# A change to a kernel

A Trainium2 kernel in raw Bass. Each change is traced through the code before it is run; then its result is given, and at the end why.

## The inputs

From the reference program:

~~~python
D_MODEL = 1024
BATCH = 1
SEQ = 256
DEPTH = 2
GRID_W = 64
CTX_LEN = 256
HEAD_DIM = 64
BLK = 128
WINDOW = 128
ROPE_THETA = 10000.0
EPS = 1e-6
NEG = -1e30
N_HEADS_A = 8
N_KV_A = 2
GROUP_A = N_HEADS_A // N_KV_A
N_HEADS_B = 8
N_KV_B = 2
GROUP_B = N_HEADS_B // N_KV_B
QA_W = N_HEADS_A * HEAD_DIM
KVA_W = N_KV_A * HEAD_DIM
QB_W = N_HEADS_B * HEAD_DIM
KVB_W = N_KV_B * HEAD_DIM
IN_AB = QA_W + 2 * KVA_W + QB_W + 2 * KVB_W
AB_SPLITS = (QA_W, QA_W + KVA_W, QA_W + 2 * KVA_W, QA_W + 2 * KVA_W + QB_W, QA_W + 2 * KVA_W + QB_W + KVB_W)
MIX_AB = QA_W + QB_W
N_HEADS_C = 8
DV_C = 2 * HEAD_DIM
IN_C = 3 * N_HEADS_C * DV_C
MIX_C = N_HEADS_C * DV_C
N_GROUPS = 4
EXPERTS_PER_GROUP = 8
N_EXPERTS = N_GROUPS * EXPERTS_PER_GROUP
TOP_K = 2
D_EXPERT = 512
N_EVEN = (DEPTH + 1) // 2
N_ODD = DEPTH // 2
NSA_HEADS = 8
NSA_KV_GROUPS = 2
NSA_HEAD_DIM = 64
NSA_BRANCHES = 3
CMP_BLOCK = 32
CMP_STRIDE = 16
CMP_HIDDEN = 256
SEL_BLOCK = 64
N_SELECT = 16
N_LOCAL = 2
MLA_HEADS = 8
def setup_inputs(seed=0):
    out = dict(first_inputs(seed))
    for name, value in second_inputs(seed + 1).items():
        if name != "x":
            out[name + "_2"] = value
    return out
def setup_inputs(seed=0):
    import zlib
    import numpy as np
    out = dict(_drawn_inputs(seed))
    spreads = {}
    factors = {'norm_mix': 3.235,
     'qn_a': 8.0,
     'kn_a': 8.0,
     'sink_a': 8.0,
     'qn_b': 8.0,
     'kn_b': 8.0,
     'qn_c': 6.568,
     'kn_c': 6.87,
     'lam_c': 2.722,
     'b_group': 5.61,
     'b_expert': 8.0,
     'cmp_pos_k_2': 7.8,
     'mla_q_norm_2': 8.0,
     'mla_kv_norm_2': 3.194,
     'nsa_out_norm_2': 4.353,
     'mla_out_norm_2': 4.192,
     'mlp_norm_2': 2.843}
    for name, (base, spread) in spreads.items():
        noise = np.random.default_rng([zlib.crc32(name.encode()), seed]).standard_normal(out[name].shape)
        drawn = base * np.exp(spread * noise) if base else spread * noise
        out[name] = __import__('jax').numpy.asarray(drawn.astype(out[name].dtype))
    for name, factor in factors.items():
        out[name] = (out[name] * factor).astype(out[name].dtype)
    return out
~~~

## The kernel

This version passes the check below. Parts that the changes do not touch are left out, as marked.

~~~python
from contextlib import ExitStack, contextmanager
import numpy as np
import concourse.bass as bass
from concourse import mybir
P = 128
D = 1024
KB = D // P
DEPTH = 2
SEQ = 256
CTX = 256
TOK = SEQ + CTX
HD = 64
NEG = -1e30
EPS = 1e-6
GROUPS, PER_GROUP, EXPERTS = 4, 8, 32
ROUTES = GROUPS + EXPERTS
SLOTS = 64
PAIRS = EXPERTS // 2
DFF = 4096
MOD_BLOCKS = 6 * D // 512
SCALE = HD ** -0.5
MLA_D = 96
MLA_SCALE = MLA_D ** -0.5
LAM_INIT = 0.8 - 0.6 * float(np.exp(-0.3))
IN2 = 1720
IN2_PAD = 2048
# ... lines 27 to 33 stand in the diff
ENTRY = 16
NOBODY = 1e6
PARAMS = [
    ("c", 2 * KB), ("norm_mix", 2 * KB), ("b_mod", 2 * 6 * KB), ("norm_ffn", 2 * KB), ("head_gain", 6 * HD), ("sink", 8), ("lam", 4 * HD),
    ("subln", 1), ("w_route", 2 * KB * ROUTES), ("b_route", 2 * ROUTES), ("attn_norm", 2 * KB), ("q_norm", 4),
    ("kv_norm", 2), ("mix_norm", 2 * KB), ("mlp_norm", 2 * KB), ("pos_k", 32), ("pos_v", 32),
    ("cmp_w2k", 2 * 2 * 128), ("cmp_w2v", 2 * 2 * 64),
]
CONSTS = [
    ("ident", 128), ("cos_ax", 128), ("sin_ax", 128), ("cos_a", 128), ("sin_a", 128), ("cos_b", 64), ("sin_b", 64),
    ("window", 512), ("causal", 128), ("cmp_add", 32), ("cmp_keep", 32), ("before", 128), ("ones", 128),
    ("slot", P), ("rank_e", EXPERTS), ("rank_g", GROUPS), ("fold", 2), ("block_diag", 8),
    ("row_base", EXPERTS), ("token", 4), ("spill", 1),
]
def offsets(spec):
    at, out = 0, {}
# ... lines 50 to 53 left out
def constants():
# ... lines 55 to 79 left out
    c["rank_e"] = np.broadcast_to(EXPERTS - np.arange(EXPERTS), (P, EXPERTS))
# ... lines 81 to 83 left out
    e = np.arange(EXPERTS)
    c["row_base"] = np.broadcast_to(SLOTS * PAIRS * (e % 2) + e // 2, (P, EXPERTS))
    c["token"] = P * np.arange(4)[None] + part[:, None]
    c["spill"] = EXPERTS * SLOTS + part[:, None]
    return np.concatenate([c[n].astype(np.float32).reshape(P, w) for n, w in CONSTS], 1)
class Slots:
    def __init__(self):
        self.places, self.at, self.count, self.user = EARLY_PLACES, 0, 0, {}
    def resize(self, size):
        self.places, self.at = list(range(size)), 0
    def take(self):
        slot = self.places[self.at % len(self.places)]
        before = self.user.get(slot)
        self.user[slot] = self.count
# ... lines 98 to 100 left out
class Tally:
    def __init__(self, sem, unit=1):
        self.sem, self.unit, self.n, self.laps = sem, unit, 0, []
# ... lines 104 to 115 left out
def laps(eng, trips, per):
    with eng.Fori(0, trips) as i:
        start = {t: t.n for t in per}
        for t, m in per.items():
            t.laps.append((i, m))
        yield i
        for t, m in per.items():
            assert t.n - start[t] == m, (t.sem, t.n - start[t], m)
            t.laps.pop()
    for t, m in per.items():
        t.n = start[t] + m * trips
def build(nc, t):
# ... lines 128 to 132 left out
    with ctx:
        def sb(name, shape, dt=f32):
            return ctx.enter_context(nc.sbuf_tensor(name, shape, dt))
        def sem(name):
            return ctx.enter_context(nc.semaphore(name))
        par, con = sb("par", [P, par_w]), sb("con", [P, con_w])
        ring = sb("ring", [P, RING, CHUNK])
        X = sb("X", [P, 4, D])
        hT = sb("hT", [P, KB, TOK])
        gate = sb("gate", [P, 2, 2, D])
        rows = sb("rows", [P, 4, D])
        arena = sb("arena", [P, 18432])
        psum = ctx.enter_context(nc.psum_tensor("psum", [P, 8, 512], f32))
        def pa(name, at=0, width=None):
            o, w = par_at[name]
            return par[:, o + at:o + at + (width or w - at)]
        def co(name, at=0, width=None):
# ... lines 150 to 155 left out
        h_rows = [nc.dram_tensor(f"h_rows{l}", (TOK // (l + 1), D), f32).ap() for l in range(DEPTH)]
        slot_table = [nc.dram_tensor(f"slot_table{l}", (EXPERTS * SLOTS + P, ENTRY), f32).ap() for l in range(DEPTH)]
# ... lines 158 to 160 left out
        slot_index = sb("slot_index", [P, PAIRS], i32)
# ... lines 162 to 194 left out
        TMP = rows[:, 3, 512:1024]
        xn = arena[:, 0:4096].rearrange("p (t n) -> p t n", t=4)
        xn_of = [arena[:, o:o + 2048].rearrange("p (t n) -> p t n", t=2) for o in (8192, 2048)]
        hrow = arena[:, 0:4096].rearrange("p (t n) -> p t n", t=4)
        facc = arena[:, 4096:8192].rearrange("p (t n) -> p t n", t=4)
# ... lines 200 to 207 stand in the diff
        siluG, act_ = arena[:, 12800:13312], arena[:, 13312:13824]
        act_by_quarter = act_.rearrange("p (f q) -> p q f", f=4)
        actT = arena[:, 13824:14336].rearrange("p (f n) -> p f n", f=4)
        ySlot = arena[:, 14336:15360]
        yLate = hT[:, 4:6, :].rearrange("p a n -> p (a n)")
        shareLate = hT[:, 6, :].rearrange("p (t n) -> p t n", t=4)
        route = arena[:, 15360:18432].rearrange("p (a t e) -> p a t e", a=16, t=4)
        counted = arena[:, 15360 + 14 * 192:15360 + 15 * 192 + 48].rearrange("p (t e) -> p t e", e=48)
        mark = sb("mark", [P, 2])
# ... lines 217 to 230 left out
        spare = gate[:, :, :, :].rearrange("p a b n -> p (a b n)")
# ... lines 232 to 242 left out
        half_sums = [x.rearrange("p a n -> p (a n)").rearrange("p (s n) -> p s n", s=4)
                     for x in (rows[:, 0:2, :], rows[:, 2:4, :], hT[:, 0:4, :], hT[:, 4:8, :])]
# ... lines 245 to 247 left out
        x_slots = [hT[:, 2 * b:2 * b + 2, :].rearrange("p a n -> p (a n)") for b in range(2)]
        def slot_at(i):
            if i < RING:
                return ring[:, i, :]
            if i < 8:
                return rows[:, 2 * (i - RING):2 * (i - RING) + 2, :].rearrange("p a n -> p (a n)")
            if i < 10:
# ... lines 255 to 265 stand in the diff
        v_step, a_step, p_step = sem("v_step"), sem("a_step"), sem("p_step")
        c_ready, mod_row = sem("c_ready"), sem("mod_row")
        x_tile = sem("x_tile")
        x_ready, ss_ready, rs_done, xn_ready, gain_ready = (sem(n) for n in ("x_ready", "ss_ready", "rs_done", "xn_ready", "gain_ready"))
        hs_ready, hs_done, rows_ready = sem("hs_ready"), sem("hs_done"), sem("rows_ready")
        att_s, att_m, att_e, att_t, att_tv, att_ta, att_pv, att_o = (
            sem(n) for n in ("att_s", "att_m", "att_e", "att_t", "att_tv", "att_ta", "att_pv", "att_o"))
        ab_scored, ab_biased, ab_exp, ab_inverse, ab_spread, ab_copied, ab_turned, ab_tv, ab_ta, ab_pv, ab_out = (
            sem("ab_" + n) for n in ("scored", "biased", "exp", "inverse", "spread", "copied", "turned", "tv", "ta", "pv", "out"))
        c_scored, c_biased, c_exp, c_mixed, c_turned, c_ta, c_pv, c_out = (
            sem("c_" + n) for n in ("scored", "biased", "exp", "mixed", "turned", "ta", "pv", "out"))
        routed, exp_ready, chosen, pick_ready, sil_ready = (
            sem(n) for n in ("routed", "exp_ready", "chosen", "pick_ready", "sil_ready"))
# ... lines 279 to 284 stand in the diff
        gate_columns, gate_turned, gate_taken, gate_stored, gate_in = (
            sem("gate_" + n) for n in ("columns", "turned", "taken", "stored", "in"))
        kv_turned = sem("kv_turned")
        half_in, half_ready, half_used, relu_done, sums_ready = (sem(n) for n in ("half_in", "half_ready", "half_used", "relu_done", "sums_ready"))
        o_turned, o_taken, mix_ready, mix_done = (sem(n) for n in ("o_turned", "o_taken", "mix_ready", "mix_done"))
        rounds_ready = sem("rounds_ready")
        late = [{n: sem(f"late_{n}{l}") for n in ("loaded", "free", "product", "v", "a", "step", "round", "added")} for l in range(2)]
# ... lines 292 to 301 left out
        def steps_ab():
            out = []
            for tile in (2, 3, 0, 1):
                nk = 512 if tile >= 2 else 256
                wide = 512 // nk
                for kind in range(2):
                    for j in range(4 // wide):
                        out.append(dict(tile=tile, nk=nk, wide=wide, kind=kind, pair=j * wide, kv=2 * kind + j * wide // 2,
                                        first=j == 0, last=j == 4 // wide - 1, unit=len(out), head=2 * j * wide))
            unit = -1
            for g in out:
                unit += g["first"]
# ... lines 314 to 319 left out
        def groups_2():
            out = []
            for m in (0, 1):
# ... lines 323 to 327 left out
                out.append(dict(nk=16, heads=parted, mask=(0, co("cmp_add", at=16 * m, width=16)), sink=None, dv=HD, scale=SCALE,
                                scores=[(q[h], half(kC, h)[:, h // 4, :]) for h in parted], pv_all=vBD, parted=True,
                                gate=(m, 0), keep=co("cmp_keep", at=16 * m, width=1), out=oA[:, m, 0:512], first=True))
                for kind in ("sel", "win", "mla"):
                    w = 0 if kind == "sel" else 1
                    for h0 in range(0, 8, 1024 // nk):
                        hs = list(range(h0, h0 + 1024 // nk))[:8]
                        g = dict(nk=nk, heads=hs, mask=(P * m, co("causal")), sink=None, dv=HD)
                        if kind != "mla":
                            hs = hs[0::2] + hs[1::2]
                            g.update(heads=hs, parted=True)
                        if kind == "mla":
                            g.update(scale=MLA_SCALE, out=oA[:, m, 512 + HD * h0:512 + HD * (hs[-1] + 1)],
# ... lines 341 to 363 left out
        def _(pool):
# ... lines 365 to 387 left out
            def pads2():
                pool.wait_ge(x_ready, 4)
# ... lines 390 to 418 left out
            def dispatch(l):
# ... lines 420 to 422 left out
                for n in range(2 * nt):
                    at = bass.IndirectOffsetOnAxis(ap=x_index[:, n:n + 1], axis=0)
                    pool.indirect_dma_start(slot_table[l], at, x_value[:, n, :], None).then_inc(x_scattered, 16)
                pool.wait_ge(h_stored, 16 * l + 16)
                pool.wait_ge(slots_ready, l + 1)
                for pair in range(1, PAIRS):
                    slots = x_slots[pair % 2]
                    pool.wait_ge(x_turned, PAIRS * l + max(1, pair - 1))
                    pool.memset(slots, 0.0).then_inc(p_step, 1)
                    pool.wait_ge(p_step, step.next())
                    at = bass.IndirectOffsetOnAxis(ap=slot_index[:, pair:pair + 1], axis=0)
                    pool.indirect_dma_start(slots, None, h_rows[l], at, bounds_check=P * nt - 1, oob_is_err=False).then_inc(x_fetched[pair % 2], 16)
# ... lines 435 to 461 left out
        def _(act):
            c_w = par_at["c"][1]
            act.dma_start(par[:, 0:c_w], t["params"][:, 0:c_w]).then_inc(c_in, 16)
            act.dma_start(par[:, c_w:FIRST_PARAMS], t["params"][:, c_w:FIRST_PARAMS]).then_inc(first_in, 16)
# ... lines 466 to 470 left out
            def so_far(sem):
                return own.setdefault(sem.name, Tally(sem)).next()
# ... lines 473 to 498 left out
            def final_squares():
                for m in range(2):
                    act.wait_ge(x_tile, tile_in.next())
                    act.activation(arena[:, D * m:D * m + D], X[:, 2 + m, :], ACT.Square, accum_out=sumsq[:, 0, m:m + 1]).then_inc(ss_ready, 1)
# ... lines 503 to 544 left out
            def project2(l):
# ... lines 546 to 553 left out
                def query_T(m):
                    act.wait_ge(mm_a, jobs.next())
                    act.activation(qT2[:, :, P * m:P * m + P], next_bank().rearrange("p (h n) -> p h n", h=4), ACT.Copy).then_inc(a_free, 1)
                def up_T(dst, m):
                    for j in range(2):
                        act.wait_ge(mm_a, jobs.next())
                        bank = next_bank()
                        act.activation(dst[0:MLA_D, 4 * j:4 * j + 4, P * m:P * m + P],
                                       bank[0:MLA_D, :].rearrange("p (h n) -> p h n", h=4), ACT.Copy).then_inc(a_free, 1)
                def keys_T(which, m):
                    act.wait_ge(mm_a, jobs.next())
                    act.activation(kSD[:, which, :, P * m:P * m + P], next_bank()[:, 0:256].rearrange("p (g n) -> p g n", g=2), ACT.Copy).then_inc(a_free, 1)
                def compressed_T(m):
# ... lines 567 to 570 left out
                    act.activation(dst[64:128], src[64:128, :, :, 1], ACT.Copy).then_inc(a_free, 1)
                    act.activation(mark[:, 1:2], par[:, 0:1], ACT.Copy).then_inc(kv_turned, 1)
# ... lines 573 to 588 left out
                act.wait_ge(used, chunks.next(4))
# ... lines 590 to 594 left out
            def mlp():
                for c in range(8):
# ... lines 597 to 603 left out
                    act.activation(mark[:, 1:2], par[:, 0:1], ACT.Copy).then_inc(relu_done, 1)
# ... lines 605 to 617 left out
            def heads_c():
                for c in range(4):
                    for tile in range(4) if c >= 2 else (2, 3):
# ... lines 621 to 624 left out
                        if c < 2:
                            cols = slice(P * (tile - 2), P * (tile - 2) + P)
                            act.activation(qC[:, 4 * c:4 * c + 4, cols], bank, ACT.Copy).then_inc(a_free, 1)
                            act.wait_ge(a_free, so_far(a_free))
                        else:
                            act.activation(kT[:, 4 * c - 8:4 * c - 4, P * tile:P * tile + P], bank, ACT.Copy).then_inc(a_free, 1)
                            act.wait_ge(a_free, so_far(a_free))
            def attention(groups):
# ... lines 633 to 645 left out
                for n in range(len(groups)):
                    act.wait_ge(att_t, turned.next())
                    if width(groups[n]) == 1024:
                        act.activation(probsT[:, (turned.n - 1) % 2, 512:1024], psum[:, 5, :], ACT.Copy).then_inc(att_ta, 1)
                        act.wait_ge(att_ta, so_far(att_ta))
                    else:
                        act.activation(mark[:, 1:2], par[:, 0:1], ACT.Copy).then_inc(att_ta, 1)
# ... lines 653 to 655 left out
            def attention_ab():
# ... lines 657 to 667 left out
                def evac(n):
                    if AB_STEPS[n]["nk"] == 512:
                        act.wait_ge(ab_turned, n + 1)
                        act.activation(probsT[:, n % 2, 512:1024], psum[:, 5, :], ACT.Copy).then_inc(ab_ta, 1)
                def spread(g):
# ... lines 673 to 675 left out
                    act.activation(inv_rows, psum[:, 7, :], ACT.Copy).then_inc(ab_copied, 1)
# ... lines 677 to 688 left out
            def attention_c():
# ... lines 690 to 696 left out
                def result(n):
                    tile, h = C_STEPS[n]
                    act.wait_ge(c_pv, n + 1)
                    act.activation(oA[:, tile, P * h:P * h + P], psum[:, 6 + n % 2, 0:P], ACT.Copy, scale=rden[:, n % 4, 0:1]).then_inc(c_out, 1)
# ... lines 701 to 703 left out
                for n in range(len(C_STEPS)):
                    act.wait_ge(c_turned, n + 1)
                    act.activation(probsT[:, n % 2, 0:512], psum[:, 4 + n % 2, :], ACT.Copy).then_inc(c_ta, 1)
# ... lines 707 to 715 left out
            def outputs_T(nt, gains=None):
                for k in range(1, KB, 2):
# ... lines 718 to 720 left out
                    act.activation(hT[:, k, 0:P * nt], bank[:, 0:P * nt], ACT.Copy, scale=scale).then_inc(a_free, 1)
                    act.wait_ge(a_free, so_far(a_free))
            def moe(l):
# ... lines 724 to 744 left out
                for tile in range(nt):
                    for h in range(2):
                        act.wait_ge(mm_a, jobs.next())
                        bank = next_bank()
                        act.activation(hrow[:, tile, :].rearrange("p (k q) -> p q k", k=KB)[:, 64 * h:64 * h + 64, :],
                                       bank.rearrange("p (q k) -> p q k", k=KB), ACT.Copy).then_inc(a_free, 1)
# ... lines 751 to 753 left out
                act.activation(mark[:, 1:2], par[:, 0:1], ACT.Copy).then_inc(hrow_ready, 1)
                def gathered(b):
                    for h in range(2):
                        act.wait_ge(mm_a, jobs.next())
                        act.activation(xgT[:, b, 4 * h:4 * h + 4, :], psum[:, 5 + h, :].rearrange("p (k n) -> p k n", k=4),
# ... lines 759 to 764 stand in the diff
                    act.activation(siluG, psum[:, 4, :], ACT.Silu).then_inc(sil_ready, 1)
                    act.wait_ge(sil_ready, so_far(sil_ready))
                    if more:
                        gathered(1 - b)
                    chunks.n += 8
                act.wait_ge(rounds_ready, l + 1)
                count = act.value_load(late_rounds[0:1, 0:1], min_val=0, max_val=nt)
                pair(0)
                with laps(act, PAIRS // 2 - 1, {jobs: 4, chunks: 24, own[sil_ready.name]: 2, own[a_free.name]: 4}):
                    for b in (1, 0):
                        pair(b)
                pair(1, more=False)
# ... lines 777 to 779 left out
                with act.If(count > 0):
                    with laps(act, nt, {product: 5 * EXPERTS, mine: 3 * EXPERTS}):
                        with laps(act, EXPERTS, {product: 5, mine: 3}):
                            act.wait_ge(s["product"], product.next())
                            act.activation(xgT[:, 0], psum[:, 5:7, :].rearrange("p a (k n) -> p (a k) n", k=4), ACT.Copy).then_inc(s["a"], 1)
# ... lines 785 to 789 left out
                            act.activation(yLate[:, 0:512], psum[:, 7, :], ACT.Copy).then_inc(s["a"], 1)
# ... lines 791 to 824 left out
        def _(dve):
# ... lines 826 to 831 left out
            def so_far(sem):
                return own.setdefault(sem.name, Tally(sem)).next()
# ... lines 834 to 857 left out
            def mod_rows(c, at=0, n=2):
                for x in range(c, c + n):
                    dve.wait_ge(used, chunks.next(2))
# ... lines 861 to 863 left out
                    dve.memset(mark[:, 0:1], 0.0).then_inc(mod_row, 1)
# ... lines 865 to 877 left out
            def take_gates(l, w):
                n = 2 * l + w
                dve.memset(mark[:, 0:1], 0.0).then_inc(gate_columns, 1)
# ... lines 881 to 884 left out
                dve.memset(mark[:, 0:1], 0.0).then_inc(gate_taken, 1)
                dve.wait_ge(gate_taken, n + 1)
            def scaled_rows(nt):
                dve.wait_ge(rs_done, norms_done.next())
                for m in range(nt):
                    dve.tensor_scalar(xn[:, m, :], X[:, 4 - nt + m, :], rstd[:, 0, m:m + 1], None, ALU.mult).then_inc(xn_ready, 1)
# ... lines 891 to 903 left out
            def scaled_half(r):
                dve.wait_ge(rs_done, norms_done.next())
                for m in (2 * r, 2 * r + 1):
                    dve.tensor_scalar(xn_of[r][:, m - 2 * r, :], X[:, m, :], rstd[:, 0, m:m + 1], None, ALU.mult).then_inc(xn_ready, 1)
# ... lines 908 to 948 left out
            def heads_ab():
                for j in range(12):
# ... lines 951 to 956 left out
                    if tile == 3:
                        dve.wait_ge(used, chunks.next(2))
# ... lines 959 to 1211 left out
            def outputs_T(nt, blocks):
                for k in blocks:
                    dve.wait_ge(mm_v, jobs.next())
                    bank = next_bank()
                    dve.tensor_scalar(hT[:, k, 0:P * nt], bank[:, 0:P * nt], sub8[:, 0:1], None, ALU.mult).then_inc(v_free, 1)
                    dve.wait_ge(v_free, so_far(v_free))
            def add_output(which, tiles):
                dve.wait_ge(gate_in, 16 if len(tiles) == 4 else 48)
                for c in range(2):
# ... lines 1221 to 1226 left out
                    for tile in tiles:
                        if tile == 3:
                            dve.wait_ge(used, chunks.next(2))
# ... lines 1230 to 1232 left out
                        dve.tensor_tensor(TMP, bank, gate[:, which, 1 if tile < 2 else 0, cols], ALU.mult).then_inc(v_free, 1)
                        dve.wait_ge(v_free, so_far(v_free))
                        done = x_tile if c else v_step
                        dve.tensor_tensor(X[:, tile, cols], X[:, tile, cols], TMP, ALU.add).then_inc(done, 1)
# ... lines 1237 to 1242 left out
                dve.memset(mark[:, 0:1], 0.0).then_inc(x_ready, 1)
                dve.wait_ge(x_ready, so_far(x_ready))
            def choose(l, nt):
# ... lines 1246 to 1298 left out
                dve.tensor_tensor(tab(0), tab(8), over(tab(2, 1, 10), EXPERTS), ALU.mult).then_inc(v_step, 1)
                dve.wait_ge(v_step, so_far(v_step))
                dve.tensor_tensor(tab(1), tab(9), over(tab(2, 1, 11), EXPERTS), ALU.mult).then_inc(v_step, 1)
# ... lines 1302 to 1312 left out
            def count_rounds(l, nt, bank):
                fullest = route[:, 11, 0, 0:1]
                dve.tensor_reduce(fullest, bank[:, EXPERTS * nt:EXPERTS * nt + EXPERTS], AX, ALU.max).then_inc(v_free, 1)
                dve.wait_ge(v_free, so_far(v_free))
                dve.tensor_scalar(route[:, 11, 0, 1:2], fullest, float(SLOTS), float(nt), ALU.is_gt, ALU.mult).then_inc(v_step, 1)
                dve.wait_ge(v_step, so_far(v_step))
                dve.tensor_copy(late_rounds[:, :], route[0:1, 11, 0, 1:2]).then_inc(rounds_ready, 1)
                dve.wait_ge(rounds_ready, so_far(rounds_ready))
            def late_rows(l, nt, count):
# ... lines 1322 to 1327 left out
                with dve.If(count > 0):
# ... lines 1329 to 1361 left out
                    for tile in range(nt):
                        f, x = facc[:, tile, :], X[:, tile + 2 * l, :]
# ... lines 1364 to 1368 left out
            def expert_gate(l, tile):
                return gate[:, 1, 1 if tile + 2 * l < 2 else 0, :]
            def moe(l):
# ... lines 1372 to 1382 left out
                def first_slots():
                    d = pick[:, 0, 0:nt, :].rearrange("p t (e s) -> p t e s", e=2)
                    for e in range(2):
                        slots = co("slot", width=SLOTS)[:, None, :].to_broadcast([P, nt, SLOTS])
                        col = route[:, 13, 0:nt, e:e + 1].to_broadcast([P, nt, SLOTS])
                        inst = dve.tensor_tensor(d[:, :, e, :], slots, col, ALU.is_equal)
                    inst.then_inc(pick_ready, 1)
                    dve.wait_ge(pick_ready, so_far(pick_ready))
                def add_pair(some):
                    for tile in some:
                        for h in range(2):
                            dve.wait_ge(mm_v, jobs.next())
                            bank = next_bank()
                            f = facc[:, tile, 512 * h:512 * h + 512]
                            dve.tensor_tensor(f, f, bank, ALU.add).then_inc(v_free, 1)
# ... lines 1398 to 1409 stand in the diff
                    dve.wait_ge(v_step, so_far(v_step))
                    weight = slot_weight[:, :, bass.ds(pair, 1)].to_broadcast([P, nt, P])
                    dve.tensor_tensor(shareT[:, 0:nt, :], shareT[:, 0:nt, :], weight, ALU.mult).then_inc(v_step, 1)
                    dve.wait_ge(v_step, so_far(v_step))
                def places():
                    def tab(a, w=EXPERTS, at=0):
                        return route[:, a, 0:nt, at:at + w]
                    dve.tensor_scalar(tab(5), tab(13), float(PAIRS), None, ALU.mult).then_inc(v_step, 1)
                    dve.wait_ge(v_step, so_far(v_step))
                    dve.tensor_tensor(tab(5), tab(5), co("row_base")[:, None, :].to_broadcast([P, nt, EXPERTS]), ALU.add)
                    dve.tensor_scalar(tab(7), tab(13), float(SLOTS), float(2 * SLOTS * EXPERTS), ALU.is_ge, ALU.mult).then_inc(v_step, 1)
# ... lines 1421 to 1435 left out
                places()
                count_rounds(l, nt, totals)
                dve.tensor_scalar(route[:, 15, 0:nt, 0:EXPERTS], route[:, 13, 0:nt, 0:EXPERTS], P - SLOTS, None, ALU.add).then_inc(v_step, 1)
                dve.wait_ge(v_step, so_far(v_step))
                dve.memset(mark[:, 0:1], 0.0).then_inc(late[l]["free"], 1)
                dve.wait_ge(late[l]["free"], so_far(late[l]["free"]))
                count = dve.value_load(late_rounds[0:1, 0:1], min_val=0, max_val=nt)
# ... lines 1443 to 1447 left out
                def settled(some):
                    for tile in some:
                        f, x = facc[:, tile, :], X[:, tile + 2 * l, :]
                        dve.tensor_tensor(f, f, expert_gate(l, tile), ALU.mult).then_inc(v_step, 1)
                        dve.wait_ge(v_step, so_far(v_step))
                        dve.tensor_tensor(x, x, f, ALU.add).then_inc(v_step, 1)
                        dve.wait_ge(v_step, so_far(v_step))
                def pair(n, adds=True, ends=False):
# ... lines 1456 to 1462 stand in the diff
                    dve.wait_ge(sil_ready, silus.next())
                    dve.tensor_tensor(act_by_quarter, quarters(bank), quarters(siluG), ALU.mult).then_inc(v_free, 1)
                    dve.wait_ge(v_free, so_far(v_free))
                    dve.wait_ge(mm_v, jobs.next())
                    bank = next_bank()
                    dve.tensor_copy(actT, bank.rearrange("p (f n) -> p f n", f=4)).then_inc(v_free, 1)
                    dve.wait_ge(v_free, so_far(v_free))
                    if adds:
                        add_pair(ORDER[l][-1:])
                    slot_shares(n)
                    if ends:
                        settled(ORDER[l][nt // 2:])
                    dve.wait_ge(mm_v, jobs.next())
                    bank = next_bank()
                    dve.tensor_copy(ySlot[:, 0:512], bank).then_inc(v_free, 1)
                    dve.wait_ge(v_free, so_far(v_free))
                    dve.wait_ge(used, chunks.next(4))
                    bank = next_bank()
                    dve.tensor_copy(ySlot[:, 512:1024], bank).then_inc(v_free, 1)
                    dve.wait_ge(v_free, so_far(v_free))
                slot_rows()
                pair(0, adds=False)
                mine = {own[v_step.name]: 4, own[v_free.name]: 2 * per_pair}
                with laps(dve, PAIRS // 2 - 1, {jobs: 2 * (per_pair - 2), chunks: 24, silus: 2, **mine}) as i:
                    for b in range(2):
                        pair(2 * i + 1 + b)
                pair(PAIRS - 1, ends=True)
                late_rows(l, nt, count)
                for tile in ORDER[l]:
                    for h in range(2):
                        cols = slice(512 * h, 512 * h + 512)
                        f, x = facc[:, tile, cols], X[:, tile + 2 * l, cols]
# ... lines 1495 to 1502 left out
                dve.memset(mark[:, 0:1], 0.0).then_inc(x_ready, 1)
                dve.wait_ge(x_ready, so_far(x_ready))
            def scaled_T(dst, bank, g):
                return dve.tensor_tensor(dst, bank.rearrange("p (k n) -> p k n", k=4), g2[:, g:g + 4, None].to_broadcast([P, 4, P]), ALU.mult)
            def row_T(m, g):
                dve.wait_ge(mm_v, jobs.next())
                scaled_T(hT[:, 0:4, P * m:P * m + P], next_bank(), g).then_inc(v_free, 1)
                dve.wait_ge(v_free, so_far(v_free))
            def output_T(l, j):
                m, h = j // 2, j % 2
                dve.wait_ge(o_turned, 4 * l + j + 1)
                scaled_T(hT[:, 4 * h:4 * h + 4, P * m:P * m + P], psum[:, turn_bank(l, j), :], G_MIX + KB * l + 4 * h).then_inc(o_taken, 1)
            def mixed_output(l):
                output_T(l, 3)
                dve.wait_ge(mix_done, 2 * l + 2)
                for h in range(2):
                    for m in range(2):
                        for c in range(2):
                            if m:
                                dve.wait_ge(used, chunks.next(1))
# ... lines 1523 to 1527 left out
                            if h and c:
                                dve.memset(mark[:, 0:1], 0.0).then_inc(x_tile, 1)
# ... lines 1530 to 1532 left out
                dve.memset(mark[:, 0:1], 0.0).then_inc(x_ready, 1)
                dve.wait_ge(x_ready, so_far(x_ready))
# ... lines 1535 to 1543 left out
            def project2(l):
                def taken(m, n=2):
                    if m:
                        dve.wait_ge(used, chunks.next(n))
# ... lines 1548 to 1623 left out
                dve.memset(mark[:, 0:1], 0.0).then_inc(routed, 1)
# ... lines 1625 to 1660 left out
            def mlp(l):
# ... lines 1662 to 1672 left out
                for c in range(8):
                    dve.wait_ge(used, chunks.next(2))
# ... lines 1675 to 1787 left out
        def _(pe):
            v_done, a_done = Tally(v_free), Tally(a_free)
            fetched = [Tally(s, 16) for s in x_fetched]
            vi, ai, slots = [0], [0], Slots()
            chunk_in = [Tally(s, 16) for s in loaded]
# ... lines 1793 to 2151 left out
            def late_products(l, nt, count):
                s = late[l]
                loads, rows_v, rows_a, added = Tally(s["loaded"], 16), Tally(s["v"]), Tally(s["a"]), Tally(s["added"])
                chunk = [ring[:, j, :] for j in range(6)]
# ... lines 2156 to 2158 left out
                with pe.If(count > 0):
                    pe.wait_ge(v_free, v_done.value())
                    pe.wait_ge(a_free, a_done.value())
                    with laps(pe, nt, {t: EXPERTS * n for t, n in per.items()}):
                        with laps(pe, EXPERTS, per):
# ... lines 2164 to 2171 left out
                            pe.wait_ge(s["loaded"], loads.next(6))
# ... lines 2173 to 2196 left out
            def moe(l):
# ... lines 2198 to 2231 left out
                def gather(h):
                    for k in range(4):
                        for m in range(nt):
# ... lines 2235 to 2237 left out
                            if kk + m == 0:
                                inst.then_inc(x_turned, 1)
# ... lines 2240 to 2249 left out
                def up(out, b):
                    for k in range(KB):
                        if k in (0, 4):
                            w = weights(2)
                        for e in range(2):
# ... lines 2255 to 2257 left out
                            if k in (3, 7):
                                inst.then_inc(used, 1)
# ... lines 2260 to 2265 left out
                def pair(b, adds=True, more=True):
                    pe.wait_ge(a_free, a_done.value())
                    up(psum[:, 4, :], b)
                    if adds:
                        pe.wait_ge(v_free, v_done.value())
                        add_pair(ORDER[l][:-1])
                    pe.wait_ge(v_free, v_done.value(back=3))
                    bank = v_bank()
                    up(bank, b)
                    if more:
                        turn_rows(1 - b)
                    pe.wait_ge(v_free, v_done.value())
                    bank = v_bank()
                    for f in range(4):
                        inst = transpose(bank[:, P * f:P * f + P], act_[:, P * f:P * f + P])
                        if more and f == 0:
                            inst.then_inc(x_turned, 1)
                    inst.then_inc(mm_v, 1)
                    if adds:
                        add_pair(ORDER[l][-1:])
                    pe.wait_ge(v_free, v_done.value(back=2 * adds))
                    outs = [v_bank(), v_bank()]
                    for f in range(4):
                        if f in (0, 2):
                            w = weights(2)
                        for h in range(2):
                            for e in range(2):
                                m = w[e].rearrange("p (k n) -> p k n", k=2)[:, f % 2, 512 * h:512 * h + 512]
                                inst = pe.matmul(outs[h][64 * e:64 * e + 64, :], actT[:, f, 64 * e:64 * e + 64], m,
                                                 start=f == 0, stop=f == 3)
                                if h and f % 2:
                                    inst.then_inc(used, 1)
                            if not h and f == 3:
                                inst.then_inc(mm_v, 1)
                pe.wait_ge(pick_ready, picks.next())
                for h in range(2):
                    gather(h)
                pe.wait_ge(rounds_ready, l + 1)
# ... lines 2304 to 2313 stand in the diff
                late_products(l, nt, count)
                pe.wait_ge(v_free, v_done.value())
                add_pair(ORDER[l])
                slots.resize(RING)
            def turn(parts):
                pe.wait_ge(rows_ready, rws.next())
                for part in parts:
                    pe.wait_ge(a_free, a_done.value(back=3))
                    bank = a_bank()
                    for j, x in enumerate(part):
                        inst = transpose(bank[0:x.shape[-1], P * j:P * j + P], x)
                    inst.then_inc(mm_a, 1)
            def project2():
                def blocks(x, w=P):
                    return [x[:, w * j:w * j + w] for j in range(x.shape[-1] // w)]
                def rows_of_block(w, n, m):
                    pe.wait_ge(v_free, v_done.value(back=3))
                    bank = v_bank()
                    for k in range(KB):
                        inst = pe.matmul(bank[:, 0:n], hT[:, k, P * m:P * m + P], w[k // 4][:, k % 4, :], start=k == 0, stop=k == KB - 1)
                        if m and k == 3:
                            inst.then_inc(used, 1)
                    inst.then_inc(used if m else mm_v, 1)
# ... lines 2337 to 2339 left out
                def queries_up(w, m):
                    for a, b in ((0, 512), (512, 768)):
# ... lines 2342 to 2345 left out
                        inst.then_inc(used if m and a else mm_v, 1)
                def kv_up(w, m):
                    for j in range(2):
# ... lines 2349 to 2351 left out
                        inst.then_inc(used if m and j else mm_v, 1)
# ... lines 2353 to 2396 left out
                for c in range(16):
                    for s in range(2):
                        inst = pe.matmul(bank[32 * s:32 * s + 30, 0:256], XB[:, s, c].rearrange("p g i -> p (g i)"),
                                         w[2 * (c // 8) + s].rearrange("p (c n) -> p c n", c=8)[:, c % 8, :], start=c == 0, stop=c == 15)
                        if c % 8 == 7:
                            inst.then_inc(used, 1)
# ... lines 2403 to 2422 left out
            def mlp(l):
                pe.wait_ge(v_free, v_done.value())
                pe.wait_ge(a_free, a_done.value())
                for c in range(8):
                    w = k512(weights(2))
                    for b in range(2):
# ... lines 2429 to 2434 left out
                        for f in range(2):
                            at = P * (2 * b + f)
                            for k in range(KB):
                                inst = pe.matmul(bank[:, SEQ * f:SEQ * f + SEQ], w[k][:, at:at + P], hT[:, k, 0:SEQ],
                                                 start=k == 0, stop=k == KB - 1)
                                if b and f and k == 3:
                                    inst.then_inc(used, 1)
                        inst.then_inc(used if b else mm_a, 1)
# ... lines 2443 to 2445 left out
                for c in range(8):
                    lower, upper = (x.rearrange("p (k n) -> p k n", k=2) for x in weights(2))
                    for j in range(2):
# ... lines 2449 to 2461 left out
                        if i < 15:
# ... lines 2463 to 2470 left out
                            if j:
                                p4.then_inc(used, 1)
                                p6.then_inc(used, 1)
                        else:
# ... lines 2475 to 2479 left out
                            product("p2", a12, upper[:, j, 0:512]).then_inc(used, 1)
                            product("p4", a22, t4, 4).then_inc(used, 1)
# ... lines 2482 to 2489 left out
            slots.places, slots.at = MIDDLE_PLACES, 0
# ... lines 2491 to 2513 left out
        def _(sp):
            freed = Tally(used)
            slots = Slots()
            def load(src):
                slot, before = slots.take()
                if before is not None:
                    freed.n = before + 1
                    sp.wait_ge(used, freed.value())
                dst = slot_at(slot)[:, 0:src.shape[1] * src.shape[2]].rearrange("p (k n) -> p k n", k=src.shape[1])
                sp.dma_start(dst, src).then_inc(loaded[slot], 16)
            def tokens():
                sp.dma_start(X[:, 2:4, :], t["x"][0].rearrange("(t p) n -> p t n", p=P)).then_inc(x_in, 16)
                sp.dma_start(X[:, 0:2, :], t["ctx"][0].rearrange("(t p) n -> p t n", p=P)).then_inc(x_in, 16)
            def matrix(w, cols, first=0):
                for c in range(first, cols):
                    for src in cols512(w, c):
                        load(src)
            def gate_load(dst, w, l, n):
                sp.wait_ge(gate_stored, 32 * l + 32)
                src = gate_rows[w:w + 1, l, 0:n].to_broadcast([P, n, D])
                sp.dma_start(dst, src).then_inc(gate_in, 16)
            def experts(l):
                def chunk(pair, j):
                    expert = bass.ds(2 * pair + j % 2, 1)
                    if j < 8:
                        load(rows_of(t["w1" if j < 4 else "w3"][l, expert], KB, 4 * (j // 2 % 2), 4))
# ... lines 2540 to 2570 stand in the diff
                rounds = sp.value_load(late_rounds[0:1, 0:1], min_val=0, max_val=nt)
                free.n = 1
                with sp.If(rounds > 0):
                    freed.n = slots.count
                    sp.wait_ge(used, freed.value())
                    with laps(sp, nt, {free: EXPERTS}):
                        with laps(sp, EXPERTS, {free: 1}) as e:
                            sp.wait_ge(late[l]["free"], free.value())
                            for j in range(6):
# ... lines 2580 to 2584 left out
                                sp.dma_start(dst, src).then_inc(late[l]["loaded"], 16)
                            free.n += 1
                sp.end_ifs()
                sp.wait_ge(late[l]["free"], rounds * EXPERTS + 1)
# ... lines 2589 to 2609 left out
            for c in range(3):
                matrix(t["w_in_ab"][0], c + 1, c)
                if c == 0:
                    sp.dma_start(con[:, P:], t["consts"][:, P:]).then_inc(params_in, 16)
                    sp.dma_start(par[:, FIRST_PARAMS:], t["params"][:, FIRST_PARAMS:]).then_inc(params_in, 16)
# ... lines 2615 to 2617 left out
            slots.places, slots.at = MIDDLE_PLACES, 0
            sp.wait_ge(xn_ready, 4)
            matrix(t["w_mod"][1], 8, 6)
            sp.wait_ge(ab_scored, 1)
            matrix(t["w_mod"][1], 11, 8)
            matrix(t["w_out_ab"][0], 1)
            sp.wait_ge(used, slots.user[13] + 1)
            tokens()
            sp.wait_ge(used, max(slots.user[8], slots.user[9]) + 1)
            gate_load(gate[:, 0], 0, 0, 2)
            slots.resize(RING)
# ... lines 2629 to 2634 stand in the diff
            for l in range(DEPTH):
                project2(l)
                compress(l)
                for h in range(2):
                    for c in range(2):
                        load(t["w_out_2"][l, 512 * h:512 * h + 512, 512 * c:512 * c + 512].rearrange("(k p) n -> p k n", p=P))
                mlp(l)
            sp.wait_ge(x_ready, 7)
            sp.dma_start(spare[:, D:2 * D], t["final_norm_2"].rearrange("(a n) -> a n", a=1).to_broadcast([P, D])).then_inc(final_in, 16)
            for m in range(2):
                sp.wait_ge(x_ready, 8 + m)
                sp.dma_start(t["out"][0, P * m:P * m + P, :], rows[:, m, :]).then_inc(out_done, 16)
            sp.wait_ge(out_done, 32)
def lay_out(inputs):
    g = {k: np.asarray(v) for k, v in inputs.items()}
# ... lines 2650 to 2682 left out
def kernel(**inputs):
# ... lines 2684 to 2687 left out
    t = {n: nc.dram_tensor("in_" + n, a.shape, mybir.dt.from_np(a.dtype), kind="ExternalInput").ap() for n, a in arrays.items()}
    t["out"] = nc.dram_tensor("out", (1, SEQ, D), mybir.dt.float32, kind="ExternalOutput").ap()
    build(nc, t)
    r = run_bass_kernel_spmd(nc, [{"in_" + n: a for n, a in arrays.items()}], core_ids=[0])
    return r.results[0]["out"]
~~~

## The check

Each version is built for the chip and then run in the instruction-level simulator with its race detector on. The run must end, and the outputs must be finite and agree with the reference within bounds. A version can fail by a data race, a semaphore race, a deadlock, NaN or inf, wrong values, a read of memory that it has not written, or a refusal by the build. The simulator fills memory that was never written with NaN and refuses most reads of bytes that still belong to an earlier tile.

## Change 1, to the kernel above

~~~diff
--- before.py
+++ after.py
@@ -27,7 +27,10 @@
 Q2, KC2, VC2, KS2, VS2, KW2, VW2, GA2, CQ2, CKV2, KR2 = 0, 512, 640, 768, 896, 1024, 1152, 1280, 1304, 1560, 1688
 RING = 6
 FIRST_PARAMS = 2 * KB + 2 * KB + 2 * 6 * KB
-EXPERT_RING = 8
+LEAD_PLACES = [[0, 1, 2, 3, 4, 5, 6, 7, 8, 14, 16, 15], [0, 1, 2, 3, 4, 5, 12, 17, 18, 8, 6, 7, 14, 16, 15]]
+STEADY_PLACES = [[0, 1, 2, 3, 4, 5, 6, 7, 8, 14, 16, 15], [8, 6, 7, 14, 16, 15, 0, 1, 2, 3, 4, 5]]
+LEAD_PAIRS = [1, 3]
+EXPERT_LAPS = [(PAIRS - 1 - n) // 2 for n in LEAD_PAIRS]
 MIDDLE_PLACES = [12, 13, 8, 9, 6, 7, 0, 1, 2, 3, 4, 5]
 EARLY_PLACES = [0, 1, 2, 3, 4, 5, 8, 9, 10, 11]
 CHUNK = 4 * 512
@@ -200,8 +203,8 @@
         xgT = arena[:, 8192:10240].rearrange("p (b k n) -> p b k n", b=2, k=KB)
         pick = arena[:, 10240:10752].rearrange("p (b t n) -> p b t n", b=1, t=4)
         slot_tab = arena[:, 10752:11008].rearrange("p (e w) -> p e w", w=ENTRY)
-        slot_token = arena[:, 11008:11072].rearrange("p (t e) -> p t e", t=4)
-        slot_weight = arena[:, 11072:11088].rearrange("p (t e) -> p t e", t=1)
+        slot_token = arena[:, 17520:17584].rearrange("p (t e) -> p t e", t=4)
+        slot_weight = arena[:, 17584:17600].rearrange("p (t e) -> p t e", t=1)
         x_value = arena[:, 11088:11216].rearrange("p (n w) -> p n w", w=ENTRY)
         share = arena[:, 11264:11776].rearrange("p (b t n) -> p b t n", b=1, t=4)
         shareT = arena[:, 12288:12800].rearrange("p (t n) -> p t n", t=4)
@@ -255,11 +258,16 @@
                 return gate[:, i - 8, :, :].rearrange("p a n -> p (a n)")
             if i < 12:
                 return arena[:, 12288 + CHUNK * (i - 10):12288 + CHUNK * (i - 9)]
-            return X[:, 2 * (i - 12):2 * (i - 12) + 2, :].rearrange("p a n -> p (a n)")
+            if i < 14:
+                return X[:, 2 * (i - 12):2 * (i - 12) + 2, :].rearrange("p a n -> p (a n)")
+            if i == 14:
+                return hT[:, 4:8, :].rearrange("p a n -> p (a n)")
+            at = {15: 10240, 16: 15360, 17: 6144, 18: 2048}[i]
+            return arena[:, at:at + CHUNK]
         params_in, consts_in, x_in, out_done = (sem(n) for n in ("params_in", "consts_in", "x_in", "out_done"))
         first_in = sem("first_in")
         zeroed = sem("zeroed")
-        loaded = [sem(f"loaded{i}") for i in range(max(MIDDLE_PLACES) + 1)]
+        loaded = [sem(f"loaded{i}") for i in range(max(LEAD_PLACES[1]) + 1)]
         used = sem("used")
         mm_v, v_free = sem("mm_v"), sem("v_free")
         mm_a, a_free = sem("mm_a"), sem("a_free")
@@ -279,6 +287,7 @@
         final_in, c_in = sem("final_in"), sem("c_in")
         cleared, blanked, x_zeroed, x_placed, x_scattered, x_turned = (sem(n) for n in ("cleared", "blanked", "x_zeroed", "x_placed", "x_scattered", "x_turned"))
         h_stored, table_in, slots_ready = sem("h_stored"), sem("table_in"), sem("slots_ready")
+        first_gathered = sem("first_gathered")
         x_fetched = [sem(f"x_fetched{b}") for b in range(2)]
         c_normed, c_squared, c_rooted, c_last = (sem("c_" + n) for n in ("normed", "squared", "rooted", "last"))
         hrow_ready = sem("hrow_ready")
@@ -759,6 +768,7 @@
                                   ACT.Copy).then_inc(a_free, 1)
                         act.wait_ge(a_free, so_far(a_free))
                 gathered(0)
+                act.activation(mark[:, 1:2], par[:, 0:1], ACT.Copy).then_inc(first_gathered, 1)
                 own.setdefault(sil_ready.name, Tally(sil_ready))
                 def pair(b, more=True):
                     act.wait_ge(used, chunks.next(4))
@@ -1398,12 +1408,11 @@
                             dve.wait_ge(v_free, so_far(v_free))
                 def slot_rows():
                     dve.wait_ge(table_in, 16 * l + 16)
+                    for tile in range(nt):
+                        dve.tensor_scalar(slot_token[:, tile, :], slot_tab[:, :, 0], -float(P * tile), None, ALU.add)
+                    dve.tensor_copy(slot_weight[:, 0, :], slot_tab[:, :, 1])
                     dve.tensor_copy(slot_index[:, :], slot_tab[:, :, 0]).then_inc(slots_ready, 1)
                     dve.wait_ge(slots_ready, so_far(slots_ready))
-                    for tile in range(nt):
-                        dve.tensor_scalar(slot_token[:, tile, :], slot_tab[:, :, 0], -float(P * tile), None, ALU.add)
-                    dve.tensor_copy(slot_weight[:, 0, :], slot_tab[:, :, 1]).then_inc(v_step, 1)
-                    dve.wait_ge(v_step, so_far(v_step))
                 def slot_shares(pair):
                     token = slot_token[:, 0:nt, bass.ds(pair, 1)].to_broadcast([P, nt, P])
                     dve.tensor_tensor(shareT[:, 0:nt, :], co("slot")[:, None, :].to_broadcast([P, nt, P]), token, ALU.is_equal).then_inc(v_step, 1)
@@ -1456,7 +1465,7 @@
                     if adds:
                         add_pair(ORDER[l][:-1])
                     if ends:
-                        dve.wait_ge(gate_in, 48 + 16 * l)
+                        dve.wait_ge(gate_in, 32 + 32 * l)
                         settled(ORDER[l][:nt // 2])
                     dve.wait_ge(used, chunks.next(8))
                     bank = next_bank()
@@ -2304,10 +2313,12 @@
                 count = pe.value_load(late_rounds[0:1, 0:1], min_val=0, max_val=nt)
                 per_pair = 4 + 2 * nt
                 tallies = {v_done: 2 * per_pair, a_done: 4, **{f: 1 for f in fetched}}
-                tallies.update({c: 24 // EXPERT_RING for c in chunk_in[:EXPERT_RING]})
-                slots.resize(EXPERT_RING)
-                pair(0, adds=False)
-                with laps(pe, PAIRS // 2 - 1, tallies):
+                tallies.update({chunk_in[i]: 2 for i in STEADY_PLACES[l]})
+                slots.places, slots.at = LEAD_PLACES[l], 0
+                for n in range(LEAD_PAIRS[l]):
+                    pair(n % 2, adds=n > 0)
+                slots.places, slots.at = STEADY_PLACES[l], 0
+                with laps(pe, EXPERT_LAPS[l], tallies):
                     for b in (1, 0):
                         pair(b)
                 pair(1, more=False)
@@ -2540,31 +2551,38 @@
                     else:
                         load(rows_of(t["w2"][l, expert], 4, 2 * ((j - 8) // 2), 2))
                 nt = 4 - 2 * l
-                slots.resize(EXPERT_RING)
-                for j in range(EXPERT_RING):
-                    if j == RING:
+                slots.places, slots.at = LEAD_PLACES[l], 0
+                for n, place in enumerate(LEAD_PLACES[l]):
+                    if n == RING:
                         sp.wait_ge(x_ready, 1 + l)
-                        if l == 0:
-                            gate_load(gate[:, 1], 1, 0, 2)
-                            gate_load(gate[:, 0, 0:1], 0, 1, 1)
-                        else:
-                            gate_load(gate[:, 1, 0:1], 1, 1, 1)
+                        gate_load(gate[:, 1, 0:nt // 2], 1, l, nt // 2)
+                    if place == 6:
                         sp.wait_ge(ss_ready, 3 + 3 * l)
-                    chunk(0, j)
-                sp.wait_ge(hrow_ready, l + 1)
-                sp.dma_start(h_rows[l].rearrange("(t p) n -> p t n", p=P), hrow[:, 0:nt, :]).then_inc(h_stored, 16)
-                sp.wait_ge(x_scattered, 16 * (8, 12)[l])
-                sp.dma_start(slot_tab, slot_table[l][0:EXPERTS * SLOTS].rearrange("(p e) w -> p e w", e=PAIRS)).then_inc(table_in, 16)
-                first, after = slots.count, PAIRS // 2 - 1
+                    if place == 14:
+                        sp.wait_ge(hrow_ready, l + 1)
+                        sp.dma_start(h_rows[l].rearrange("(t p) n -> p t n", p=P), hrow[:, 0:nt, :]).then_inc(h_stored, 16)
+                        sp.wait_ge(x_turned, PAIRS * l + 1)
+                    if place == 16:
+                        sp.wait_ge(rounds_ready, l + 1)
+                    if place == 15:
+                        sp.wait_ge(x_scattered, 16 * (8, 12)[l])
+                        sp.dma_start(slot_tab, slot_table[l][0:EXPERTS * SLOTS].rearrange("(p e) w -> p e w", e=PAIRS)).then_inc(table_in, 16)
+                        sp.wait_ge(first_gathered, l + 1)
+                        sp.wait_ge(slots_ready, l + 1)
+                    chunk(n // 12, n % 12)
+                for n in range(len(LEAD_PLACES[l]), 12 * LEAD_PAIRS[l]):
+                    chunk(n // 12, n % 12)
+                slots.places, slots.at = STEADY_PLACES[l], 0
+                first, after = slots.count, EXPERT_LAPS[l]
                 with sp.Fori(0, after) as i:
                     freed.laps = [(i, 24)]
-                    for j in range(EXPERT_RING, EXPERT_RING + 24):
-                        chunk(2 * i + j // 12, j % 12)
+                    for j in range(24):
+                        chunk(2 * i + LEAD_PAIRS[l] + j // 12, j % 12)
                     freed.laps = []
                 slots.count = first + 24 * after
-                slots.user = {s: n + 24 * (after - 1) for s, n in slots.user.items()}
-                for j in range(EXPERT_RING, 24):
-                    chunk(PAIRS - 2 + j // 12, j % 12)
+                slots.user.update({s: slots.user[s] + 24 * (after - 1) for s in STEADY_PLACES[l]})
+                for j in range(12):
+                    chunk(PAIRS - 1, j)
                 slots.resize(RING)
                 free = Tally(late[l]["free"])
                 sp.wait_ge(rounds_ready, l + 1)
@@ -2629,6 +2647,8 @@
             matrix(t["w_mod"][1], 12, 11)
             matrix(t["w_out_ab"][0], 2, 1)
             experts(0)
+            sp.wait_ge(used, slots.user[8] + 1)
+            gate_load(gate[:, 0, 0:1], 0, 1, 1)
             matrix(t["w_in_c"][0], 6)
             matrix(t["w_out_c"][0], 2)
             experts(1)
~~~

### Trace

1. Hunks in order.
 - Constants: EXPERT_RING becomes LEAD_PLACES, STEADY_PLACES, LEAD_PAIRS [1, 3] and EXPERT_LAPS.
 - slot_token moves to arena 17520:17584 and slot_weight to 17584:17600.
 - slot_at gains places 14 (hT blocks 4 to 7), 15 (arena 10240), 16 (15360), 17 (6144) and 18 (2048).
 - `loaded` grows to 19 semaphores; `first_gathered` is added, and ACT increments it after `gathered(0)`.
 - slot_rows increments only slots_ready, on its last copy.
 - The expert-gate wait becomes 32 + 32l.
 - PE and SP follow the new place lists; the layer-1 row of gate[:,0] loads after experts(0).

2. Trip counts. EXPERT_LAPS is (16-1-1)//2 = 7 and (16-1-3)//2 = 6. PE runs 1+14+1 = 16 pairs, then 3+12+1 = 16. The buffers b run 0; 1,0; ...; 1 in layer 0 and 0,1,0; 1,0; ...; 1 in layer 1. Both alternate. SP loads chunks of pair 2i+1 or 2i+3, and last pair 15. In layer 1 the last trip i=5 gives pairs 13 and 14. The engines agree.

3. Does SP wait for the right earlier user inside Fori? In layer 0 the lead is 12 chunks over 12 places and the steady list is the same, so each reuse is 12 chunks back. In layer 1, 36 lead chunks run over 15 places. Chunks 24 to 29 land in 8,6,7,14,16,15, and chunks 30 to 35 in 0 to 5. The steady list starts 8,6,7,14,16,15,0..5, so chunk 36 follows chunk 24 in place 8, and chunk 47 follows 35 in place 5. The distance is 12 everywhere, which `freed.laps = [(i, 24)]` carries through the middle trips. After the loop, `slots.user[s] + 24 * (after - 1)` shifts only steady places, so 12, 17 and 18 keep their true users. PE's `chunk_in[i]: 2` is right for 24 chunks over 12 places.

4. Place 14, hT blocks 4 to 7. Could hT still be read? SP waits hrow_ready, after all hT rows are turned, and then `x_turned >= PAIRS*l + 1`, which the first gather matmul gives. The Trainium skill's page on TensorE says matmuls complete in program order, so earlier hT reads are over. The x_slots take blocks 0 to 3. yLate and shareLate use 4 to 6, but only in the late branch, after DVE's last pair has waited for PE's final `used`. Closed.

5. Place 15, arena 10240:12288, covers pick, slot_tab, x_value and share.
 - x_value: `x_scattered` at 128, then 192, means the scatters are complete.
 - pick: `first_gathered` follows ACT's evacuation of both gather halves, which follows PE's reads.
 - slot_tab: `slots_ready` is now on the last of its three kinds of reader.
 - Late pick and share writes follow the last w2 use, chunk 11, because DVE waits `used` before its last ySlot copy.
 The weights and tokens formerly inside this range moved out.

6. slot_rows lost its v_step increment. Is slot_shares ordered after the token writes? The copy carrying slots_ready is issued last on DVE, and DVE waits for it. The page on VectorE says a semaphore or an intervening instruction is needed for a same-engine read, and here the wait exists. The lap budget `own[v_step.name]: 4` counts only pair-body steps, so the removed one, outside the loop, does not disturb it.

7. Place 16 spans 15360:17408, tables 0 to 9 and most of 10. `rounds_ready` comes after places() and the fullest reduction. Printed DVE work after it touches tables 13 and 15 only, from 17856 up. slot_token begins at 15360 + 11*192 + 48 = 17520, in table 11 from tile 1; fullest and its flag are columns 17472 and 17473. There is no overlap. The tables that late_rows reads lie in left-out lines; the printed ones are above 17408.

8. Among the expert place lists, places 12, 17 and 18 serve layer 1 only. X[:,0:2] is context, and the layer's tiles are `tile + 2*l`, 2 and 3. With nt = 2, facc stops at 6144 and hrow at 2048. SP waits `x_ready >= 2` at n=6 before any of the three, so the output projection is done. Any memset of facc is unprinted; printed accesses index by tile below nt. Places 6 and 7 keep the ss_ready wait.

9. gate_in. Increments are 16 at first, 32 for gate[:,1] in layer 0, 48 for the layer-1 row and 64 for the layer-1 expert gate. The readers wait 16, 32, 48 and 64. Can the third DMA meet the wait for 32? SP first waits for the last use of place 8, chunk 8 of pair 15, a w2 chunk. PE uses it after transposing act_, which DVE writes after its gate_in wait. So 32 was already observed. The fourth is issued after x_ready 2, beyond the wait for 48. No semaphore race. Place 8 itself is gate[:,0], last read before x_ready; the row load into it waits `slots.user[8] + 1`.

10. Deadlock check on SP. For place 15, SP needs slots_ready, which needs table_in, issued just before it. first_gathered needs PE's two gathers, which precede pair(0) and consume no chunk. hrow_ready, rounds_ready and x_scattered come from routing work that needs no expert chunk. Pool's fetch waits for h_stored, issued before place 14's x_turned wait. In layer 0 all this lies before chunks 9 to 11 of pair 0, w2 chunks. In layer 1 it lies at chunks 12 to 14. PE's earlier matmuls do not need them. No cycle appears.

11. Semaphores: five places plus one name are added. The allocations in the printed lines come to 127, against the 256 on the core, of which some are reserved. SBUF does not grow. first_gathered reaches 1 and 2, with the wait at l+1. The ACT mark copy is a legal small SBUF write, in order on its engine.

12. The riskiest new access is the place-15 load over pick, slot_tab and x_value. It is closed by the waits on x_scattered, first_gathered and slots_ready. What stays open is unprinted use of route table 11 or of tables below 17408 by the late path. Nothing printed fails, so the forecast is a pass.

Verdict before the run: it passes the check (chance of passing: 80 in 100).

### Result

The version failed with a data race.

~~~text
RaceCondition: Single-core race (core 0)
WRITE(gate) without proper synchronization with prior op READ(gate) which is DVE instruction #903, but this WRITE is only synchronized with DVE instructions through #900. The current op is SDMA packets on HWDGE queue of SP (qSPDynamicHW) engines 0,1,2,3,4,5,6,7,8,9,10,11,12,13,14,15 (#287 on engine 0).
Prior Instruction I-3773 : DVE TensorTensor wait:S[used]>=264 out=[dt.float32@rows_set+3584:[[4096, 128], [1, 512]]] in=[dt.float32@psum_set+1536:[[4096, 128], [1, 512]], dt.float32@gate_set:[[4096, 128], [1, 512]]] op=AluOpType.mult  update:S[v_free]++1
Current Instruction I-11937 :  SP DMACopy wait:S[used]>=247 out=[dt.float32@gate_set:[[4096, 128], [1, 2048]]] in=[dt.float32@in_w2_set+17301504:[[4096, 128], [1, 2048]]] queue=qSPDynamicHW mode=Copy oob_is_err=True cce_op=AluOpType.bypass single_packet=False ant_dge_precooked=True  update:S[loaded8]+=16
~~~

## Trying a fix

The current write is SP's load of w2 layer 1, expert 1 (17301504 / 524288 = 33): chunk 9, placed at 8, gate[:,0]. The prior read, DVE #903, is add_output's multiply by gate[:,0] into TMP. The load waits for used >= 247, its place's previous chunk; its synchronization reaches only DVE #900. At n == RING, SP waits for x_ready 1 + l, thus 2. DVE raises x_ready in add_output and moe: 1, 2, 3, 4 over the two layers. So 2 ends moe(0), before add_output of layer 1. The new LEAD_PLACES[1] puts 8 ahead of 6, whose ss_ready wait used to come first. The repair must order gate, before any chunk overwrites it, after layer 1's add_output. Waiting for 1 + 2l also puts the fourth gate_in increment after the reader of 48.

~~~diff
--- before.py
+++ after.py
@@ -2555,5 +2555,5 @@
                 for n, place in enumerate(LEAD_PLACES[l]):
                     if n == RING:
-                        sp.wait_ge(x_ready, 1 + l)
+                        sp.wait_ge(x_ready, 1 + 2 * l)
                         gate_load(gate[:, 1, 0:nt // 2], 1, l, nt // 2)
                     if place == 6:
~~~

Layer 0 still waits for 1; layer 1 waits for 3, after every gate multiply and X addition of the projection. No deadlock is expected: the row DMA that completes 48 and all w_out_c chunks are issued before this wait, and x_ready 4 needs later expert chunks. No semaphore or space is added. The remaining risk is a later load into places 17, 18, 14, 16 or 15 in layer 1 that meets an access in left-out lines. Chance of passing: 80 in 100.

The patched version passed the check.

The run confirms that waiting for 3 in layer 1 removes the race and that no other shows; the patched version was not run on a chip. It cures the fault. Chunks 6 to 8 and the layer-1 expert-gate load can no longer overlap the C output.

## Why change 1 failed

A DMA may overwrite rows only after their last reader, and PE's `used` does not count DVE's reads. The Trainium skill's overview says engines run independently and unsynchronised access to one memory is a real hazard. A chip has the same missing order and could multiply by expert weights; whether its timing does so is not run. Before the change `EXPERT_RING = 8` kept expert chunks out of `gate`.

The trace in hindsight. Step 9 failed: "Place 8 itself is gate[:,0], last read before x_ready". It named no `x_ready` value and looked at the row load after `experts(0)`, not at the chunk load in `experts(1)`. Step 8 made the same error: "SP waits `x_ready >= 2` ... so the output projection is done". `pool.wait_ge(x_ready, 4)` in `pads2` and `sp.wait_ge(x_ready, 7)` before the final load agree with a count of two increments per layer.

Step 9 also called the fourth gate load "beyond the wait for 48". That wait belongs to the C `add_output`, after value 2. In the failing version the printed lines do not show whether something else ordered it: SP had reached `used >= 266`, but the waits of PE's output products are left out, and the run reported only the data race. The patched version orders it through `x_ready` itself.

Step 3 checked only place reuse. Reuse by `used` orders a load after the place's previous chunk, not after the reads of the gate rows loaded into place 8 since then.

To carry over. When a load ring gains places that alias a live buffer, list every milestone increment in order and check, for each layer, that the awaited value follows that buffer's last read. PE's `used` count alone does not show that DVE has finished; it does so only where PE had waited, by the counted matmul, for that DVE work, directly or through another engine.
